# A change to a kernel

A Trainium2 kernel in Tile. Each change is traced through the code before it is run; then its result is given, and at the end why.

## The inputs

From the reference program:

~~~python
D_MODEL = 1024
BATCH = 1
SEQ = 256
DEPTH = 2
CHUNK = 64
D_MIX = D_MODEL
CONV_GROUPS = 8
CONV_GROUP_DIM = 64
W_CONV = CONV_GROUPS * CONV_GROUP_DIM
CONV_K = 3
LRU_HEADS = 8
LRU_HEAD_DIM = 64
W_LRU = LRU_HEADS * LRU_HEAD_DIM
LRU_CONV_K = 4
RG_C = 8.0
D_IN_TOT = 3 * W_CONV + 2 * W_LRU
D_FF = 3584
N_EXPERTS = 8
TOP_K = 2
N_DENSE = (DEPTH + 1) // 2
N_MOE = DEPTH // 2
EPS = 1e-6
kernel_name = "hybrid_shortconv_rglru_moe_trunk"
_drawn_inputs = setup_inputs
def setup_inputs(seed: int = 0) -> dict:
    key = jax.random.key(seed)
    ks = jax.random.split(key, 24)
    f32 = jnp.float32
    nrm = lambda k, shape, fan_in: jax.random.normal(k, shape, f32) * (fan_in ** -0.5)
    u = jax.random.uniform(ks[11], (DEPTH, W_LRU), f32, minval=0.9, maxval=0.999)
    a0 = u ** (1.0 / RG_C)
    lam = jnp.log(a0) - jnp.log1p(-a0)
    return {
        "x": jax.random.normal(ks[0], (BATCH, SEQ, D_MODEL), f32),
        "norm_mix": 1.0 + 0.02 * jax.random.normal(ks[1], (DEPTH, D_MODEL), f32),
        "norm_ffn": 1.0 + 0.02 * jax.random.normal(ks[2], (DEPTH, D_MODEL), f32),
        "norm_final": 1.0 + 0.02 * jax.random.normal(ks[3], (D_MODEL,), f32),
        "w_in": nrm(ks[4], (DEPTH, D_MODEL, D_IN_TOT), D_MODEL),
        "conv_w": nrm(ks[5], (DEPTH, CONV_K, W_CONV), CONV_K),
        "lru_conv_w": nrm(ks[6], (DEPTH, LRU_CONV_K, W_LRU), LRU_CONV_K),
        "lru_conv_b": 0.02 * jax.random.normal(ks[7], (DEPTH, W_LRU), f32),
        "lru_wa": nrm(ks[8], (DEPTH, LRU_HEADS, LRU_HEAD_DIM, LRU_HEAD_DIM), LRU_HEAD_DIM),
        "lru_ba": 0.02 * jax.random.normal(ks[9], (DEPTH, W_LRU), f32),
        "lru_wx": nrm(ks[10], (DEPTH, LRU_HEADS, LRU_HEAD_DIM, LRU_HEAD_DIM), LRU_HEAD_DIM),
        "lru_bx": 0.02 * jax.random.normal(ks[12], (DEPTH, W_LRU), f32),
        "lru_lambda": lam,
        "w_out": nrm(ks[13], (DEPTH, D_MIX, D_MODEL), D_MIX),
        "ffn_w_gate": nrm(ks[14], (N_DENSE, D_MODEL, D_FF), D_MODEL),
        "ffn_w_up": nrm(ks[15], (N_DENSE, D_MODEL, D_FF), D_MODEL),
        "ffn_w_down": nrm(ks[16], (N_DENSE, D_FF, D_MODEL), D_FF),
        "w_router": nrm(ks[17], (N_MOE, D_MODEL, N_EXPERTS), D_MODEL),
        "moe_w_gate": nrm(ks[18], (N_MOE, N_EXPERTS, D_MODEL, D_FF), D_MODEL),
        "moe_w_up": nrm(ks[19], (N_MOE, N_EXPERTS, D_MODEL, D_FF), D_MODEL),
        "moe_w_down": nrm(ks[20], (N_MOE, N_EXPERTS, D_FF, D_MODEL), D_FF),
    }
def setup_inputs(seed=0):
    import zlib
    import numpy as np
    out = dict(_drawn_inputs(seed))
    spreads = {}
    factors = {'norm_final': 8.996, 'lru_ba': 26.99, 'lru_bx': 8.0}
    for name, (base, spread) in spreads.items():
        noise = np.random.default_rng([zlib.crc32(name.encode()), seed]).standard_normal(out[name].shape)
        drawn = base * np.exp(spread * noise) if base else spread * noise
        out[name] = __import__('jax').numpy.asarray(drawn.astype(out[name].dtype))
    for name, factor in factors.items():
        out[name] = (out[name] * factor).astype(out[name].dtype)
    return out
~~~

## The kernel

This version passes the check below. Lines that stand in the diff are not repeated here, as marked.

~~~python
from contextlib import ExitStack
import concourse.bass as bass
import concourse.tile as tile
from concourse import mybir
from concourse._compat import with_exitstack
F32 = mybir.dt.float32
F16 = mybir.dt.float16
I32 = mybir.dt.int32
AF = mybir.ActivationFunctionType
OP = mybir.AluOpType
PSUM = bass.MemoryType.PSUM
P = 128
T = 256
D = 1024
KD = D // P
NE = 8
NG = 14
CAP = 96
EPS = 1e-6
SX = 16.0
SY = 4.0
# ... lines 22 to 29 stand in the diff
                  ("bx", 8), ("lam", 8), ("wr", 64)):
    _SMALL[_name] = (_n, _n + _w)
    _n += _w
NSMALL = _n
@with_exitstack
def trunk(ctx: ExitStack, tc: tile.TileContext, x, w, small, gates, last, out):
    nc = tc.nc
    V, S, PE, G = nc.vector, nc.scalar, nc.tensor, nc.gpsimd
    const = ctx.enter_context(tc.tile_pool(name="const", bufs=1))
    rawp = ctx.enter_context(tc.tile_pool(name="rawp", bufs=RAW))
    spl = ctx.enter_context(tc.tile_pool(name="spl", bufs=SPLIT))
    wk = ctx.enter_context(tc.tile_pool(name="wk", bufs=1))
    pp = ctx.enter_context(tc.tile_pool(name="pp", bufs=4, space=PSUM))
    def t4(n, shape=(P, 4, T), dt=F32, **kw):
        return wk.tile(list(shape), dt, name=n, tag=n, **kw)
    def mm(shape=(P, 2, T), dt=F32):
        return pp.tile(list(shape), dt, name="mm", tag="mm", bufs=4)
    def acc(shape=(P, 2, T), dt=F32):
        return pp.tile(list(shape), dt, name="acc", tag="acc", bufs=4)
    xT = t4("xT", (P, KD, T))
    for k in range(0, KD, 2):
        nc.sync.dma_start(xT[:, k:k + 2], x[:, k:k + 2])
    sm = const.tile([P, NSMALL], F32, name="sm")
    nc.sync.dma_start(sm, small)
    par = {n: sm[:, a:b] for n, (a, b) in _SMALL.items()}
    raw, parts = {}, {}
    state = {"loaded": 0, "split": 0}
    NT = w.shape[0]
    def load(upto):
# ... lines 59 to 71 stand in the diff
            i = state["split"]
            load(i + 1)
# ... lines 74 to 82 stand in the diff
    identf = const.tile([P, P], F32, name="identf")
    V.tensor_scalar(identf, jp, 0.0, None, op0=OP.is_equal)
    onesf = const.tile([P, 1], F32, name="onesf")
    V.memset(onesf, 1.0)
    nsp = const.tile([P, 8], F32, name="nsp")
    psp = const.tile([P, 8], F32, name="psp")
    lws = const.tile([P, 32], F32, name="lws")
    wrg = const.tile([P, KD, NE], F32, name="wrg")
    def constants():
        lam = par["lam"]
        lt = const.tile([P, 6, 8], F32, name="lt")
        V.tensor_scalar(lt[:, 0], lam, -1.0, None, op0=OP.mult)
        V.tensor_tensor(lt[:, 1], lam, lt[:, 0], op=OP.min)
        S.activation(lt[:, 2], lt[:, 1], AF.Exp)
        V.tensor_scalar(lt[:, 3], lt[:, 2], 2.0, None, op0=OP.add)
        V.reciprocal(lt[:, 3], lt[:, 3])
        V.tensor_tensor(lt[:, 2], lt[:, 2], lt[:, 3], op=OP.mult)
        V.tensor_tensor(lt[:, 3], lt[:, 2], lt[:, 2], op=OP.mult)
        V.tensor_scalar(lt[:, 4], lt[:, 3], 1.0 / 17.0, None, op0=OP.mult)
        for k in range(7, 0, -1):
            V.scalar_tensor_tensor(lt[:, 4], lt[:, 4], 1.0 / (2 * k + 1), lt[:, 3], op0=OP.add, op1=OP.mult)
        V.scalar_tensor_tensor(lt[:, 4], lt[:, 4], 1.0, lt[:, 2], op0=OP.add, op1=OP.mult)
        V.tensor_scalar(lt[:, 5], lt[:, 0], 0.0, 4.0, op0=OP.max, op1=OP.mult)
        V.scalar_tensor_tensor(psp, lt[:, 4], 8.0, lt[:, 5], op0=OP.mult, op1=OP.add)
        V.scalar_tensor_tensor(psp, lt[:, 4], 8.0, psp, op0=OP.mult, op1=OP.add)
        V.scalar_tensor_tensor(psp, lt[:, 5], 1.0, psp, op0=OP.mult, op1=OP.add)
        V.tensor_scalar(nsp, psp, -1.0, None, op0=OP.mult)
        V.tensor_tensor(wrg, par["wr"].rearrange("p (k e) -> p k e", k=KD),
                        par["nf"][:, 8:16, None].to_broadcast([P, KD, NE]), op=OP.mult)
    nrm = {}
    def squares(ssq, sqs):
# ... lines 114 to 124 stand in the diff
        S.activation(sd, sd, AF.Sqrt)
        V.reciprocal(r, sd)
        return r, sd
    def spread(cols, o):
        for c in range(2):
            PE.transpose(o[:, c * P:(c + 1) * P], cols[:, c:c + 1].to_broadcast([P, P]), identf)
    def limited(sd):
        sdl = wk.tile([P, 2], F32, name="sdl", bufs=2)
        rl = wk.tile([P, 2], F32, name="rl", bufs=2)
        V.tensor_scalar(sdl, sd, 1.0 / (8.0 * SX), None, op0=OP.max)
        V.reciprocal(rl, sdl)
        o = mm((P, T))
        spread(rl, o)
        rs = wk.tile([P, T], F32, name="rs", bufs=2)
# ... lines 139 to 158 stand in the diff
        for k in range(KD):
            chunk(h, k, gcol, o)
        nrm["rr"] = None
        return h, sd
    def residual(accs, gcol):
        sqs = [t4("uc"), t4("r")]
        h = t4("h", (P, 2, KD, T), F16)
        for d in range(KD):
            V.scalar_tensor_tensor(xT[:, d], accs[d // 2][:, d % 2], OUT_SCALE, xT[:, d], op0=OP.mult, op1=OP.add)
            chunk(h, d, gcol, nrm["rs"])
            S.activation(sqs[d // 4][:, d % 4], xT[:, d], AF.Square)
        got = {}
# ... lines 171 to 177 stand in the diff
        def finish():
            o = acc((P, T))
            spread(got["q"], o)
            nrm["rr"] = wk.tile([P, T], F32, name="rr", bufs=2)
            S.activation(nrm["rr"], o, AF.Copy)
            return got["sd"]
        return h, sums, finish
# ... lines 185 to 193 stand in the diff
        pos["t"] += n
        return list(range(i, i + n))
    def proj(h, look):
        (i,) = take()
        split(i + 1)
        wt = parts.pop(i)
        o = mm()
        for k in range(KD):
            for c in range(2):
                mm3(o[:, c], wt, slice(k * 256 + c * P, k * 256 + (c + 1) * P), h[:, 0, k], h[:, 1, k],
                    start=(k == 0 and c == 0), stop=(k == KD - 1))
        split(i + 1 + look)
        return o
    def mixer(l, h, sums, finish, later):
        deferred = sums is not None
        cw = par["cw"][:, l * 12:(l + 1) * 12].rearrange("p (j k) -> p j k", j=4)
        lw = (par["lw"] if deferred else lws)[:, l * 16:(l + 1) * 16].rearrange("p (j k) -> p j k", j=4)
        col = lambda n, j: par[n][:, l * 4 + j:l * 4 + j + 1]
        us = [proj(h, 2) for s in range(2)]
        if deferred:
            sums()
        gs = [proj(h, 2)]
        sd = finish()
        rr = nrm["rr"]
        uc = t4("uc")
        for s in range(2):
            o = us[s]
            if rr is not None:
                u = t4(("cs", "a")[s], (P, 2, T))
                V.tensor_tensor(u, o, both(rr), op=OP.mult)
                o = u
            for c in range(2):
                j = 2 * s + c
                S.activation(uc[:, j], o[:, c], AF.Identity, scale=lw[:, j, 3:4], bias=col("lb", j))
                for d in range(1, 4):
                    V.scalar_tensor_tensor(uc[:, j, d:], o[:, c, :T - d], lw[:, j, 3 - d:4 - d], uc[:, j, d:],
                                           op0=OP.mult, op1=OP.add)
        gs.append(proj(h, 2))
        later(sd)
        ge = t4("ge")
        for s in range(2):
            o = gs[s]
            sl = slice(2 * s, 2 * s + 2)
            if rr is not None:
                V.tensor_tensor(ge[:, sl], o, both(rr), op=OP.mult)
                S.activation(ge[:, sl], ge[:, sl], AF.Gelu_apprx_tanh)
            else:
                S.activation(ge[:, sl], o, AF.Gelu_apprx_tanh, scale=IN_SCALE)
# ... lines 242 to 254 stand in the diff
            sl = slice(2 * s, 2 * s + 2)
            if rr is not None:
                V.tensor_tensor(cs[:, sl], o, both(rr2), op=OP.mult)
# ... lines 258 to 263 stand in the diff
            S.activation(th[:, j], r[:, j], AF.Tanh, scale=psp[:, l * 4 + j:l * 4 + j + 1])
        a2 = t4("r")
        S.activation(a2, a, AF.Square)
        V.tensor_tensor(ig, ig, uc, op=OP.mult)
        V.scalar_tensor_tensor(th, a2, 1.0, th, op0=OP.add, op1=OP.mult)
        V.memset(a[:, :, 0:1], 0.0)
        S.activation(th, th, AF.Sqrt)
        c_gate(1)
        V.tensor_tensor(th, th, ig, op=OP.mult)
        flat = lambda t: t.rearrange("p j t -> p (j t)")
        hs = t4("uc")
        V.tensor_tensor_scan(flat(hs), flat(a), flat(th), 0.0, op0=OP.mult, op1=OP.add)
        yb = wk.tile([P, 2, 4, T], F16, name="yb", tag="ge")
        yf = t4("r")
        V.scalar_tensor_tensor(yf, hs, SY, ge, op0=OP.mult, op1=OP.mult)
        S.activation(yb[:, 0], yf, AF.Copy)
        V.tensor_tensor(yb[:, 1], yf, yb[:, 0], op=OP.subtract)
        cv, co = t4("ig"), t4("a")
        for s in range(2):
            o = proj(h, 2)
            V.tensor_tensor(cv[:, 2 * s:2 * s + 2], o, cs[:, 2 * s:2 * s + 2], op=OP.mult)
            for j in (2 * s, 2 * s + 1):
                S.activation(co[:, j], cv[:, j], AF.Copy, scale=cw[:, j, 2:3])
                for d in range(1, 3):
                    V.scalar_tensor_tensor(co[:, j, d:], cv[:, j, :T - d], cw[:, j, 2 - d:3 - d], co[:, j, d:],
                                           op0=OP.mult, op1=OP.add)
            if rr is not None:
                V.tensor_tensor(co[:, 2 * s:2 * s + 2], co[:, 2 * s:2 * s + 2], both(rr), op=OP.mult)
        ya = t4("th")
        yc = wk.tile([P, 2, 4, T], F16, name="yc", tag="cs")
        b_scale = SY if rr is not None else SY * IN_SCALE
        for s in range(2):
            o = proj(h, 2)
            sl = slice(2 * s, 2 * s + 2)
            V.scalar_tensor_tensor(ya[:, sl], o, b_scale, co[:, sl], op0=OP.mult, op1=OP.mult)
            S.activation(yc[:, 0, sl], ya[:, sl], AF.Copy)
            V.tensor_tensor(yc[:, 1, sl], ya[:, sl], yc[:, 0, sl], op=OP.subtract)
        accs = [acc() for _ in range(4)]
        for n, kk in enumerate((4, 6, 0, 2)):
            (i,) = take()
            split(i + 1)
            wt = parts.pop(i)
            order = [(q, d) for q in range(2) for d in range(KD)]
            if n == 3:
                order = [(q, d) for d in range(KD) for q in range(2)]
            for q, d in order:
                y, k = (yb, kk + q - 4) if kk >= 4 else (yc, kk + q)
                mm3(accs[d // 2][:, d % 2], wt, slice(q * D + d * P, q * D + (d + 1) * P), y[:, 0, k], y[:, 1, k],
                    start=(n == 0 and q == 0 and d % 2 == 0), stop=(n == 3 and q == 1))
            split(i + 3)
        return accs
    def gate_up(ig, iu, h, n, between=None):
        if isinstance(iu, int):
            split(iu + 1)
        wts = [parts.pop(ig), parts.pop(iu)]
        if 4 * n <= 512:
            banks = [mm((P, 2, 2, n))]
            o = [[banks[0][:, a, c] for c in range(2)] for a in range(2)]
            first = {(0, 0)}
        else:
            banks = [mm((P, 2, n)) for _ in range(2)]
            o = [[banks[c][:, a] for c in range(2)] for a in range(2)]
            first = {(0, 0), (0, 1)}
        for a in range(2):
            for k in range(KD):
                for c in range(2):
                    mm3(o[a][c], wts[a], slice(k * 256 + c * P, k * 256 + (c + 1) * P), h(0, k), h(1, k),
                        start=(k == 0 and (a, c) in first), stop=(k == KD - 1))
# ... lines 332 to 349 stand in the diff
            V.tensor_tensor(hd[:, 1, sl], hf, hd[:, 0, sl], op=OP.subtract)
        return hd
    def ffn(l, h, sums, finish, later):
        hh = lambda part, k: h[:, part, k]
        accs = []
        def down(g, i, hd):
            split(i + 1)
            wt = parts.pop(i)
            if g == 0:
                accs.extend(acc() for _ in range(4))
            order = [(c, d) for c in range(2) for d in range(KD)]
            if g == NG - 1:
                order = [(c, d) for d in range(KD) for c in range(2)]
# ... lines 363 to 368 stand in the diff
            banks = gate_up(ig, iu, hh, T, finish if g == 1 else None)
            split(idn + 1 + 3)
            if g == 0:
                sums()
# ... lines 373 to 381 stand in the diff
        while waiting:
            down(*waiting.pop(0))
        return accs
    def moe(l, accs):
        base = pos["t"]
        gcol = par["nf"][:, l * 8:(l + 1) * 8]
        B = lambda n, *s, dt=F32: wk.tile([P, *s], dt, name=n)
        half = D // 2
# ... lines 390 to 413 stand in the diff
        V.tensor_tensor(above, lj, le, op=OP.is_gt)
        V.tensor_tensor(same, lj, le, op=OP.is_equal)
        V.tensor_tensor(same, same, earlier[:, None].to_broadcast([P, 2, NE, NE]), op=OP.mult)
        V.tensor_tensor(above, above, same, op=OP.add)
        rk, sel = B("rk", 2, NE), B("sel", 2, NE)
        V.tensor_reduce(rk, above, axis=mybir.AxisListType.X, op=OP.add)
        V.tensor_scalar(sel, rk, 2.0, None, op0=OP.is_lt)
        cnt = mm((P, 2, NE))
        PE.matmul(cnt[:, 0], upto, sel[:, 0], start=True, stop=True, skip_group_check=True)
        PE.matmul(cnt[:, 1], onesq, sel[:, 0], start=False, stop=False, skip_group_check=True)
        PE.matmul(cnt[:, 1], upto, sel[:, 1], start=False, stop=True, skip_group_check=True)
        slot = B("slot", 2, NE)
        V.tensor_tensor(slot, cnt, sel, op=OP.mult)
        rS = B("rS", 2)
        V.tensor_tensor(rS, ss[:, 0], ss[:, 1], op=OP.add)
        V.tensor_scalar(rS, rS, 1.0 / (D * SX * SX), EPS / (SX * SX), op0=OP.mult, op1=OP.add)
        S.activation(rS, rS, AF.Sqrt)
        V.reciprocal(rS, rS)
        def gather(e):
            oh = wk.tile([P, 2, CAP], F32, name="oh", tag="rs", bufs=2)
# ... lines 434 to 448 stand in the diff
            return he
        hes = {0: gather(0)}
        mx, ex, sv = B("mx", 2), B("ex", 2, NE), B("sv", 2)
        V.tensor_reduce(mx, lg, axis=mybir.AxisListType.X, op=OP.max)
        V.tensor_tensor(ex, lg, mx[:, :, None].to_broadcast([P, 2, NE]), op=OP.subtract)
        for c in range(2):
            V.tensor_scalar(ex[:, c], ex[:, c], rS[:, c:c + 1], 1.0 / SX, op0=OP.mult, op1=OP.mult)
        S.activation(ex, ex, AF.Exp)
        V.tensor_tensor(ex, ex, sel, op=OP.mult)
        V.tensor_reduce(sv, ex, axis=mybir.AxisListType.X, op=OP.add)
        V.reciprocal(sv, sv)
        comb = B("comb", 2, NE)
        V.tensor_tensor(comb, ex, sv[:, :, None].to_broadcast([P, 2, NE]), op=OP.mult)
        most, mx1, mxi = B("most", NE), B("mx1", 1), B("mxi", 1, dt=I32)
        total = mm((P, NE))
        for c in range(2):
            PE.matmul(total, onesq, sel[:, c], start=(c == 0), stop=(c == 1))
        V.tensor_copy(most, total)
        V.tensor_reduce(mx1, most, axis=mybir.AxisListType.X, op=OP.max)
        V.tensor_copy(mxi, mx1)
        sgt = {}
# ... lines 470 to 476 stand in the diff
            S.activation(sgt[e], o, AF.Copy)
        steps = [(e, g) for e in range(NE) for g in range(NG)]
        eaccs = {}
        yt = t4("xT", (P, 2, D))
        def down(e, g, i, hd):
            split(i + 1)
            wt = parts.pop(i)
            if g == 0:
                eaccs[e] = [acc((CAP, half)) for _ in range(2)]
# ... lines 486 to 496 stand in the diff
        def combine(e, ye):
            for c in range(2):
                for q in range(2):
                    o = mm((P, half))
                    sl = slice(q * half, (q + 1) * half)
                    PE.matmul(o, sgt[e][:, c * P:(c + 1) * P], ye[:, sl], start=True, stop=True)
                    V.tensor_tensor(yt[:, c, sl], o, (xt if e == 0 else yt)[:, c, sl], op=OP.add)
        before, ready = None, None
        for e, g in steps:
            ig, iu, idn = take(3)
            he = hes[e]
            banks = gate_up(ig, iu, lambda part, k: he[:, k, part], CAP)
            split(idn + 1 + 3)
            if g == 3:
# ... lines 511 to 517 stand in the diff
            if before is not None:
                down(*before)
# ... lines 520 to 525 stand in the diff
        with tc.If(longest > CAP):
# ... lines 527 to 535 stand in the diff
                    PE.matmul(o, xt[:, c, k * P:(k + 1) * P], dg, start=True, stop=True)
                    cs = slice(c * P, (c + 1) * P)
                    S.activation(h[:, 0, k, cs], o, AF.Copy, scale=gcol[:, k:k + 1])
                    V.scalar_tensor_tensor(h[:, 1, k, cs], o, gcol[:, k:k + 1], h[:, 0, k, cs], op0=OP.mult,
                                           op1=OP.subtract)
            hh = lambda part, k: h[:, part, k]
            for e in range(NE):
                with tc.For_i(0, NG, 1) as g:
                    for n in range(3):
                        r = rawp.tile([P, 2048], F32, name="raw")
                        at = g * 3 + (base + e * NG * 3 + n)
# ... lines 547 to 553 stand in the diff
                            o = mm((P, half))
# ... lines 555 to 561 stand in the diff
                                                   op1=OP.add)
        return yt
    def routing_constants():
        V.tensor_scalar(upto, jp, 0.0, None, op0=OP.is_ge)
        V.memset(onesq, 1.0)
        G.iota(earlier, pattern=[[1, NE], [-1, NE]], base=0, channel_multiplier=0, allow_small_or_imprecise_dtypes=True)
        V.tensor_scalar(earlier, earlier, 0.0, None, op0=OP.is_gt)
        G.iota(iota1, pattern=[[1, CAP]], base=1, channel_multiplier=0, allow_small_or_imprecise_dtypes=True)
    upto = const.tile([P, P], F32, name="upto")
    onesq = const.tile([P, P], F32, name="onesq")
    earlier = const.tile([P, NE, NE], F32, name="earlier")
    iota1 = const.tile([P, CAP], F32, name="iota1")
    nm, nf = par["nm"], par["nf"]
    h, sd = first_norm(nm[:, 0:8])
    V.tensor_scalar(lws, par["lw"], IN_SCALE, None, op0=OP.mult)
    def later0(sd):
        constants()
        limited(sd)
    accs = mixer(0, h, None, lambda: sd, later0)
    h, sums, finish = residual(accs, nf[:, 0:8])
    def later1():
        routing_constants()
# ... lines 584 to 605 stand in the diff
    tiles = []
    def mix(l):
        a = w_in[l].reshape(KD, P, 5, 2, 256)[:, :, [3, 4, 0, 2, 1]]
        tiles.append(a.transpose(2, 3, 1, 0, 4).reshape(10, P, 2048))
        b = w_out[l].reshape(4, 2, P, D)[[2, 3, 0, 1]]
        tiles.append(b.transpose(0, 2, 1, 3).reshape(4, P, 2048))
    def swiglu(wg, wu, wd):
        n = wg.shape[0]
        a = [m.reshape(n, KD, P, NG, 256).transpose(0, 3, 2, 1, 4).reshape(n, NG, 1, P, 2048) for m in (wg, wu)]
        a.append(wd.reshape(n, NG, 2, P, D).transpose(0, 1, 3, 2, 4).reshape(n, NG, 1, P, 2048))
        tiles.append(np.concatenate(a, axis=2).reshape(n * NG * 3, P, 2048))
    mix(0)
    swiglu(f("ffn_w_gate"), f("ffn_w_up"), f("ffn_w_down"))
    mix(1)
    swiglu(f("moe_w_gate")[0], f("moe_w_up")[0], f("moe_w_down")[0])
    return np.concatenate(tiles, axis=0)
def _layout(np, inputs):
    a = lambda n: np.asarray(inputs[n])
    cols = lambda m: m.reshape(-1, P).T
    conv = lambda m: m.reshape(2, -1, 4, P).transpose(3, 0, 2, 1).reshape(P, -1)
    small = np.concatenate([
        cols(a("norm_mix")), cols(a("norm_ffn")), cols(a("norm_final")), conv(a("conv_w")), conv(a("lru_conv_w")),
        cols(a("lru_conv_b")), cols(a("lru_ba")), cols(a("lru_bx")), cols(a("lru_lambda")),
        a("w_router")[0].reshape(KD, P, NE).transpose(1, 0, 2).reshape(P, -1),
    ], axis=1)
    gates = np.zeros((P, 2, 2, 4, P), a("lru_wa").dtype)
    for n, name in enumerate(("lru_wa", "lru_wx")):
        m = a(name).reshape(2, 4, 2, 64, 64)
        for s in range(2):
            gates[s * 64:(s + 1) * 64, :, n, :, s * 64:(s + 1) * 64] = m[:, :, s].transpose(2, 0, 1, 3)
    x = a("x")[0].reshape(T, KD, P).transpose(2, 1, 0)
    return {"x": x, "w": _stream(np, inputs), "small": small, "gates": gates, "last": a("norm_final")}
def kernel(**inputs):
    import numpy as np
    import concourse.bacc as bacc
    from concourse.bass_utils import run_bass_kernel_spmd
    nc = bacc.Bacc("TRN2", target_bir_lowering=False, num_devices=1)
    arrays, args = {}, []
    for name, v in _layout(np, inputs).items():
        v = np.ascontiguousarray(v)
        arrays[f"in_{name}"] = v
        args.append(nc.dram_tensor(f"in_{name}", v.shape, mybir.dt.from_np(v.dtype), kind="ExternalInput").ap())
    args.append(nc.dram_tensor("out_0", (T, D), F32, kind="ExternalOutput").ap())
    with tile.TileContext(nc) as tc:
        trunk(tc, *args)
    r = run_bass_kernel_spmd(nc, [arrays], core_ids=[0])
    return r.results[0]["out_0"].reshape(1, T, D)
~~~

## The check

Each version is built for the chip and then run in the instruction-level simulator with its race detector on. The run must end, and the outputs must be finite and agree with the reference within bounds. A version can fail by a data race, a semaphore race, a deadlock, NaN or inf, wrong values, a read of memory that it has not written, or a refusal by the build. The simulator fills memory that was never written with NaN and refuses most reads of bytes that still belong to an earlier tile. Tile gives a tile its slot at its first write; tiles of one tag take their slots in the order in which the code first writes them, while other ready work may be reordered; a deadlock over slots is found when the kernel is built.

## Change 1, to the kernel above

~~~diff
--- before.py
+++ after.py
@@ -22,8 +22,10 @@
 SW = 256.0
 IN_SCALE = 1.0 / (SX * SW)
 OUT_SCALE = 1.0 / (SY * SW)
-RAW = 8
-SPLIT = 8
+RAW = 9
+SPLIT = 9
+MOE = 28 + 3 * NG
+SPARE = (("gw", "ig"), ("th", "cs"))
 _SMALL = {}
 _n = 0
 for _name, _w in (("nm", 16), ("nf", 16), ("nl", 8), ("cw", 24), ("lw", 32), ("lb", 8), ("ba", 8),
@@ -59,13 +61,23 @@
         while state["loaded"] < min(upto, NT):
             i = state["loaded"]
             t = rawp.tile([P, 2048], F32, name="raw")
-            nc.sync.dma_start(t, w[i])
+            for sl in pieces(i):
+                nc.sync.dma_start(t[:, sl], w[i][:, sl])
             raw[i] = t
             state["loaded"] += 1
+    def pieces(i):
+        n = 2 if i in (0, NT - 1) else 1
+        return [slice(j * 2048 // n, (j + 1) * 2048 // n) for j in range(n)]
     def split_tile(i, r):
-        hl = spl.tile([P, 2, 2048], F16, name="hl")
-        S.activation(hl[:, 0], r, AF.Copy, scale=SW)
-        V.scalar_tensor_tensor(hl[:, 1], r, SW, hl[:, 0], op0=OP.mult, op1=OP.subtract)
+        at = (i - MOE) % (SPLIT + len(SPARE)) - SPLIT if isinstance(i, int) and i >= MOE else -1
+        if at >= 0:
+            hl = [wk.tile([P, 2048], F16, name=f"part{j}", tag=SPARE[at][j]) for j in range(2)]
+        else:
+            t = spl.tile([P, 2, 2048], F16, name="hl")
+            hl = [t[:, 0], t[:, 1]]
+        for sl in pieces(i):
+            S.activation(hl[0][:, sl], r[:, sl], AF.Copy, scale=SW)
+            V.scalar_tensor_tensor(hl[1][:, sl], r[:, sl], SW, hl[0][:, sl], op0=OP.mult, op1=OP.subtract)
         parts[i] = hl
     def split(upto):
         while state["split"] < min(upto, NT):
@@ -74,9 +86,12 @@
             split_tile(i, raw.pop(i))
             state["split"] += 1
             load(i + 1 + RAW)
+    def gate_weights(l):
+        t = t4("gw", (P, 2, 4, P))
+        nc.sync.dma_start(t, gates[:, l])
+        return t
     load(4)
-    gw = t4("gw", (P, 2, 2, 4, P))
-    nc.sync.dma_start(gw, gates)
+    gw = {0: gate_weights(0)}
     load(RAW)
     jp = const.tile([P, P], I32, name="jp")
     G.iota(jp, pattern=[[1, P]], base=0, channel_multiplier=-1)
@@ -114,11 +129,12 @@
         V.tensor_tensor(sqs[0], sqs[0], sqs[1], op=OP.add)
         V.tensor_tensor(sqs[0][:, 0:2], sqs[0][:, 0:2], sqs[0][:, 2:4], op=OP.add)
         V.tensor_tensor(ssq, sqs[0][:, 0], sqs[0][:, 1], op=OP.add)
-    def rows(ssq):
+    def rows(sqs):
         ms = acc((P, 2))
-        for c in range(2):
-            PE.matmul(ms[:, c:c + 1], ssq[:, c * P:(c + 1) * P], onesf, start=(c == 0), stop=(c == 1),
-                      skip_group_check=True)
+        for n, sq in enumerate(sqs):
+            for c in range(2):
+                PE.matmul(ms[:, c:c + 1], sq[:, c * P:(c + 1) * P], onesf, start=(n == 0 and c == 0),
+                          stop=(n == len(sqs) - 1), skip_group_check=True)
         sd = wk.tile([P, 2], F32, name="sd", bufs=2)
         r = wk.tile([P, 2], F32, name="rn", bufs=2)
         V.tensor_scalar(sd, ms, 1.0 / (D * SX * SX), EPS / (SX * SX), op0=OP.mult, op1=OP.add)
@@ -139,20 +155,15 @@
         S.activation(rs, o, AF.Copy)
         nrm["rs"], nrm["sdl"] = rs, sdl
     def chunk(h, k, gcol, scale):
-        xs = wk.tile([P, T], F32, name="xs", bufs=3)
+        xs = wk.tile([P, T], F32, name="xs", bufs=2)
         V.scalar_tensor_tensor(xs, xT[:, k], gcol[:, k:k + 1], scale, op0=OP.mult, op1=OP.mult)
         S.activation(h[:, 0, k], xs, AF.Copy)
         V.tensor_tensor(h[:, 1, k], xs, h[:, 0, k], op=OP.subtract)
     def first_norm(gcol):
         sqs = [t4("uc"), t4("ge")]
-        ssq = wk.tile([P, T], F32, name="ssq")
         for k in range(KD):
             S.activation(sqs[k // 4][:, k % 4], xT[:, k], AF.Square)
-            if k == 1:
-                V.tensor_tensor(ssq, sqs[0][:, 0], sqs[0][:, 1], op=OP.add)
-            elif k > 1:
-                V.tensor_tensor(ssq, ssq, sqs[k // 4][:, k % 4], op=OP.add)
-        r, sd = rows(ssq)
+        r, sd = rows([sqs[k // 4][:, k % 4] for k in range(KD)])
         o = mm((P, T))
         spread(r, o)
         h = t4("h", (P, 2, KD, T), F16)
@@ -171,7 +182,7 @@
         def sums():
             ssq = wk.tile([P, T], F32, name="ssq")
             squares(ssq, sqs)
-            r, sd = rows(ssq)
+            r, sd = rows([ssq])
             q = wk.tile([P, 2], F32, name="q", bufs=2)
             V.scalar_tensor_tensor(q, r, IN_SCALE, nrm["sdl"], op0=OP.mult, op1=OP.mult)
             got["q"], got["sd"] = q, sd
@@ -185,9 +196,9 @@
     def both(row):
         return row[:, None, :].to_broadcast([P, 2, T])
     def mm3(o, wt, cols, a_hi, a_lo, start, stop):
-        PE.matmul(o, wt[:, 0, cols], a_hi, start=start, stop=False, skip_group_check=True)
-        PE.matmul(o, wt[:, 0, cols], a_lo, start=False, stop=False, skip_group_check=True)
-        PE.matmul(o, wt[:, 1, cols], a_hi, start=False, stop=stop, skip_group_check=True)
+        PE.matmul(o, wt[0][:, cols], a_hi, start=start, stop=False, skip_group_check=True)
+        PE.matmul(o, wt[0][:, cols], a_lo, start=False, stop=False, skip_group_check=True)
+        PE.matmul(o, wt[1][:, cols], a_hi, start=False, stop=stop, skip_group_check=True)
     pos = {"t": 0}
     def take(n=1):
         i = pos["t"]
@@ -242,13 +253,6 @@
         if rr is not None:
             rr2 = wk.tile([P, T], F32, name="rr2")
             V.tensor_tensor(rr2, rr, rr, op=OP.mult)
-        r, ig = t4("r"), t4("ig")
-        for j in range(4):
-            o = mm()
-            for a in range(2):
-                PE.matmul(o[:, a], gw[:, l, a, j], uc[:, j], start=(a == 0), stop=True, skip_group_check=True)
-            S.activation(r[:, j], o[:, 0], AF.Sigmoid, bias=col("ba", j))
-            S.activation(ig[:, j], o[:, 1], AF.Sigmoid, bias=col("bx", j))
         cs = t4("cs")
         def c_gate(s):
             o = proj(h, 2)
@@ -258,6 +262,13 @@
             else:
                 S.activation(cs[:, sl], o, AF.Copy, scale=IN_SCALE * IN_SCALE)
         c_gate(0)
+        r, ig = t4("r"), t4("ig")
+        for j in range(4):
+            o = mm()
+            for a in range(2):
+                PE.matmul(o[:, a], gw[l][:, a, j], uc[:, j], start=(a == 0), stop=True, skip_group_check=True)
+            S.activation(r[:, j], o[:, 0], AF.Sigmoid, bias=col("ba", j))
+            S.activation(ig[:, j], o[:, 1], AF.Sigmoid, bias=col("bx", j))
         a, th = t4("a"), t4("th")
         for j in range(4):
             S.activation(a[:, j], r[:, j], AF.Exp, scale=nsp[:, l * 4 + j:l * 4 + j + 1])
@@ -332,18 +343,17 @@
             if a == 0 and between is not None:
                 between()
         return banks
-    def hidden(banks, n, rr=None):
-        hd = wk.tile([P, 2, 2, n], F16, name="hd", tag="hd", bufs=3)
+    def hidden(banks, n, hd, rr=None, tags=("ssq", "rr2")):
         for b, bank in enumerate(banks):
-            shape = list(bank.shape[:1]) + list(bank.shape[2:])
-            scale = IN_SCALE
             if rr is not None:
                 gu = wk.tile([P, 2, T], F32, name="gu", tag=("uc", "ge")[b])
                 V.tensor_tensor(gu, bank, both(rr), op=OP.mult)
-                bank, scale = gu, 1.0
-            sg = wk.tile(shape, F32, name="sg", tag="sg", bufs=2)
+                bank, scale, sg, hf = gu, 1.0, gu[:, 0], gu[:, 1]
+            else:
+                shape = list(bank.shape[:1]) + list(bank.shape[2:])
+                scale = IN_SCALE
+                sg, hf = [wk.tile(shape, F32, name=f"sg{i}", tag=t) for i, t in enumerate(tags)]
             S.activation(sg, bank[:, 0], AF.Silu, scale=scale)
-            hf = wk.tile(shape, F32, name="hf", tag="hf", bufs=2)
             V.scalar_tensor_tensor(hf, bank[:, 1], scale * SY, sg, op0=OP.mult, op1=OP.mult)
             sl = slice(0, 2) if len(banks) == 1 else b
             S.activation(hd[:, 0, sl], hf, AF.Copy)
@@ -363,6 +373,8 @@
             for c, d in order:
                 mm3(accs[d // 2][:, d % 2], wt, slice(c * D + d * P, c * D + (d + 1) * P), hd[:, 0, c], hd[:, 1, c],
                     start=(g == 0 and c == 0 and d % 2 == 0), stop=(g == NG - 1 and c == 1))
+        def space(g):
+            return wk.tile([P, 2, 2, T], F16, name="hd", tag=("cs", "a", "th")[g % 3])
         waiting = []
         for g in range(NG):
             ig, iu, idn = take(3)
@@ -373,9 +385,9 @@
                 held = (banks, idn)
                 continue
             if g == 1:
-                waiting.append((0, held[1], hidden(held[0], T, nrm["rr"])))
+                waiting.append((0, held[1], hidden(held[0], T, space(0), nrm["rr"])))
                 later()
-            hd = hidden(banks, T, nrm["rr"])
+            hd = hidden(banks, T, space(g), nrm["rr"])
             waiting.append((g, idn, hd))
             if 0 < g < NG - 1:
                 down(*waiting.pop(0))
@@ -390,24 +402,24 @@
         xt = wk.tile([P, 2, D], F32, name="xt", tag="h")
         logit = mm((P, 2, NE))
         ss = B("ss", 2, 2)
-        tr = {}
         for d in range(KD):
             V.scalar_tensor_tensor(xT[:, d], accs[d // 2][:, d % 2], OUT_SCALE, xT[:, d], op0=OP.mult, op1=OP.add)
             for c in range(2):
                 PE.matmul(logit[:, c], xT[:, d, c * P:(c + 1) * P], wrg[:, d], start=(d == 0 and c == 0),
                           stop=(d == KD - 1), skip_group_check=True)
-            if d % 4 == 0:
-                tr = {c: acc((P, half)) for c in range(2)}
-            for c in range(2):
-                PE.transpose(tr[c][:, d % 4 * P:(d % 4 + 1) * P], xT[:, d, c * P:(c + 1) * P], identf)
-            if d % 4 == 3:
-                q = d // 4
-                for c in range(2):
-                    S.activation(xt[:, c, q * half:(q + 1) * half], tr[c], AF.Copy)
-                    junk = t4(("cs", "th")[c], (P, half))
-                    S.activation(junk, xt[:, c, q * half:(q + 1) * half], AF.Square, accum_out=ss[:, q, c:c + 1])
         lg = B("lg", 2, NE)
         V.tensor_copy(lg, logit)
+        for q in range(2):
+            for c in range(2):
+                tr = acc((P, half))
+                for z in range(4):
+                    PE.transpose(tr[:, z * P:(z + 1) * P], xT[:, 4 * q + z, c * P:(c + 1) * P], identf)
+                junk = t4(("uc", "ge")[c], (P, half))
+                S.activation(junk, tr, AF.Square, accum_out=ss[:, q, c:c + 1])
+                if q == 0:
+                    V.tensor_copy(xt[:, c, q * half:(q + 1) * half], tr)
+                else:
+                    S.activation(xt[:, c, q * half:(q + 1) * half], tr, AF.Copy)
         above, same = B("above", 2, NE, NE), B("same", 2, NE, NE)
         lj = lg[:, :, None, :].to_broadcast([P, 2, NE, NE])
         le = lg[:, :, :, None].to_broadcast([P, 2, NE, NE])
@@ -434,15 +446,15 @@
             for c in range(2):
                 V.tensor_scalar(oh[:, c], iota1, slot[:, c, e:e + 1], rS[:, c:c + 1], op0=OP.is_equal, op1=OP.mult)
             he = wk.tile([P, KD, 2, CAP], F16, name="he", tag=("uc", "ge")[e % 2])
-            for q in range(2):
-                o = mm((P, 4, CAP))
-                for z in range(4):
-                    k = 4 * q + z
+            for q in range(4):
+                o = mm((P, 2, CAP))
+                for z in range(2):
+                    k = 2 * q + z
                     for c in range(2):
                         PE.matmul(o[:, z], xt[:, c, k * P:(k + 1) * P], oh[:, c], start=(z == 0 and c == 0),
                                   stop=(c == 1), skip_group_check=True)
-                for z in range(4):
-                    k = 4 * q + z
+                for z in range(2):
+                    k = 2 * q + z
                     S.activation(he[:, k, 0], o[:, z], AF.Copy, scale=gcol[:, k:k + 1])
                     V.scalar_tensor_tensor(he[:, k, 1], o[:, z], gcol[:, k:k + 1], he[:, k, 0], op0=OP.mult,
                                            op1=OP.subtract)
@@ -470,7 +482,7 @@
         def scatter_weights(e):
             o = mm((CAP, T))
             for c in range(2):
-                sg = wk.tile([P, CAP], F32, name="sgw", tag="xs", bufs=3)
+                sg = wk.tile([P, CAP], F32, name="sgw", bufs=2)
                 V.tensor_scalar(sg, iota1, slot[:, c, e:e + 1], comb[:, c, e:e + 1], op0=OP.is_equal, op1=OP.mult)
                 PE.transpose(o[:, c * P:(c + 1) * P], sg, identf)
             sgt[e] = wk.tile([CAP, T], F32, name="sgt", tag="rr", bufs=2)
@@ -486,11 +498,11 @@
             for c in range(2):
                 for part, wpart in ((0, 0), (0, 1), (1, 0)):
                     for q in range(2):
-                        PE.matmul(eaccs[e][q], hd[:, part, c], wt[:, wpart, c * D + q * half:c * D + (q + 1) * half],
+                        PE.matmul(eaccs[e][q], hd[:, part, c], wt[wpart][:, c * D + q * half:c * D + (q + 1) * half],
                                   start=(g == 0 and c == 0 and part == 0 and wpart == 0),
                                   stop=(g == NG - 1 and c == 1 and part == 1), skip_group_check=True)
         def evacuate(e):
-            ye = wk.tile([CAP, D], F32, name="ye", tag=("r", "ig")[e % 2])
+            ye = wk.tile([CAP, D], F32, name="ye", tag="r")
             for q in range(2):
                 S.activation(ye[:, q * half:(q + 1) * half], eaccs[e][q], AF.Copy, scale=OUT_SCALE)
             return ye
@@ -511,7 +523,7 @@
                 scatter_weights(e)
             if g == 11 and e + 1 < NE:
                 hes[e + 1] = gather(e + 1)
-            hd = hidden(banks, CAP)
+            hd = hidden(banks, CAP, wk.tile([P, 2, 2, CAP], F16, name="hdm", tag="xs", bufs=2))
             if ready is not None:
                 combine(*ready)
                 ready = None
@@ -520,6 +532,9 @@
                 if before[1] == NG - 1:
                     ready = (before[0], evacuate(before[0]))
             before = (e, g, idn, hd)
+        ready = B("ready", 1)
+        V.tensor_scalar(ready, before[3][:, 1, 1, 0:1], 0.0, 1.0, op0=OP.mult, op1=OP.add)
+        S.activation(ready, ready, AF.Sqrt)
         down(*before)
         combine(NE - 1, evacuate(NE - 1))
         longest = nc.values_load(mxi[0:1, 0:1], min_val=0, max_val=T)
@@ -527,9 +542,9 @@
             over = B("over", 2, NE)
             V.tensor_scalar(over, slot, float(CAP), OUT_SCALE, op0=OP.is_gt, op1=OP.mult)
             V.tensor_tensor(over, over, comb, op=OP.mult)
-            h = wk.tile([P, 2, KD, T], F16, name="hall", tag="gw")
-            for c in range(2):
-                dg = t4("th", (P, P))
+            h = spl.tile([P, 2, KD, T], F16, name="hall", tag="hl")
+            for c in range(2):
+                dg = t4("uc", (P, P))
                 V.tensor_scalar(dg, identf, rS[:, c:c + 1], None, op0=OP.mult)
                 for k in range(KD):
                     o = mm((P, P))
@@ -547,7 +562,7 @@
                         nc.sync.dma_start(r, w[bass.ds(at, 1)].rearrange("o p c -> (o p) c"))
                         split_tile(("spill", n), r)
                     banks = gate_up(("spill", 0), ("spill", 1), hh, T)
-                    hd = hidden(banks, T)
+                    hd = hidden(banks, T, wk.tile([P, 2, 2, T], F16, name="hds", tag="a"), tags=("uc", "ge"))
                     wt = parts.pop(("spill", 2))
                     for c in range(2):
                         for q in range(2):
@@ -555,7 +570,7 @@
                             for z in range(2):
                                 for n, (part, wpart) in enumerate(((0, 0), (0, 1), (1, 0))):
                                     PE.matmul(o, hd[:, part, z, c * P:(c + 1) * P],
-                                              wt[:, wpart, z * D + q * half:z * D + (q + 1) * half],
+                                              wt[wpart][:, z * D + q * half:z * D + (q + 1) * half],
                                               start=(z == 0 and n == 0), stop=(z == 1 and n == 2))
                             sl = slice(q * half, (q + 1) * half)
                             V.scalar_tensor_tensor(yt[:, c, sl], o, over[:, c, e:e + 1], yt[:, c, sl], op0=OP.mult,
@@ -584,22 +599,29 @@
         limited(nrm["sd1"])
     def finish1():
         nrm["sd1"] = finish()
+    gw[1] = gate_weights(1)
     accs = ffn(0, h, sums, finish1, later1)
     h, sums, finish = residual(accs, nm[:, 8:16])
     accs = mixer(1, h, sums, finish, lambda sd: None)
     gl = t4("a", (P, D))
     nc.sync.dma_start(gl, last.partition_broadcast(P))
     yt = moe(1, accs)
+    half = D // 2
+    fs = wk.tile([P, 2, 2], F32, name="fs")
+    fr = wk.tile([P, 2], F32, name="fr")
     for c in range(2):
-        junk = t4(("cs", "th")[c], (P, D))
-        fs = wk.tile([P, 1], F32, name="fs", bufs=2)
-        S.activation(junk, yt[:, c], AF.Square, accum_out=fs)
-        V.tensor_scalar(fs, fs, 1.0 / D, EPS, op0=OP.mult, op1=OP.add)
-        S.activation(fs, fs, AF.Sqrt)
-        V.reciprocal(fs, fs)
+        for q in range(2):
+            junk = t4(("cs", "th")[q], (P, half))
+            S.activation(junk, yt[:, c, q * half:(q + 1) * half], AF.Square, accum_out=fs[:, c, q:q + 1])
+        V.tensor_tensor(fr[:, c:c + 1], fs[:, c, 0:1], fs[:, c, 1:2], op=OP.add)
+        V.tensor_scalar(fr[:, c:c + 1], fr[:, c:c + 1], 1.0 / D, EPS, op0=OP.mult, op1=OP.add)
+        S.activation(fr[:, c:c + 1], fr[:, c:c + 1], AF.Sqrt)
+        V.reciprocal(fr[:, c:c + 1], fr[:, c:c + 1])
         ot = t4(("uc", "ge")[c], (P, D))
-        V.scalar_tensor_tensor(ot, yt[:, c], fs, gl, op0=OP.mult, op1=OP.mult)
-        nc.sync.dma_start(out[c * P:(c + 1) * P], ot)
+        for q in range(2):
+            sl = slice(q * half, (q + 1) * half)
+            V.scalar_tensor_tensor(ot[:, sl], yt[:, c, sl], fr[:, c:c + 1], gl[:, sl], op0=OP.mult, op1=OP.mult)
+            nc.sync.dma_start(out[c * P:(c + 1) * P, sl], ot[:, sl])
 def _stream(np, inputs):
     f = lambda n: np.ascontiguousarray(inputs[n], dtype=None)
     w_in, w_out = f("w_in"), f("w_out")
~~~

### Trace

1. The hunks, in order.
 - RAW and SPLIT go from 8 to 9; `MOE = 28 + 3 * NG` = 70; `SPARE` names tags gw, ig, th, cs.
 - `load`, `pieces`, `split_tile`: tiles 0 and NT-1 move in halves; some MoE tiles split into two `wk` tiles; `parts[i]` becomes a list.
 - `gate_weights(l)`: tag gw shrinks from 8 KiB to 4 KiB, one tile per layer.
 - `rows(sqs)`: accumulates over a list, in an acc bank.
 - `chunk`: xs goes from 3 bufs to 2. `first_norm`: no running sum.
 - `mm3`: indexes a list. `mixer`: `c_gate(0)` moves before the r and ig gates.
 - `hidden`: the caller supplies hd; sg and hf take tags, default ssq and rr2.
 - `ffn`: hd in cs, a, th by g % 3.
 - `moe` head: transposes moved after the logits; junk in uc and ge.
 - `gather`: four PSUM tiles instead of two. sgw has its own tag; ye only in r; hdm in xs; a small `ready` tile.
 - Spill branch: hall in `spl` tag hl, dg in uc, hds in tag a, sg and hf in uc and ge.
 - Tail: gw[1] loaded before `ffn`; the final norm by halves.

2. Space, in bytes per partition. rawp 9 × 8192 = 73728, spl the same: 147456. Tags xT and h at 8192 each: 16384. Tags gw, uc, ge, r, ig, th, cs, a at 4096: 32768. ssq 1024, rs 2048, rr 2048, rr2 1024, xs 2048, sgw 768: 8960. const: sm 768, jp, identf, upto and onesq 2048, earlier 256, iota1 384, wrg 256, lt 192, lws 128, onesf, nsp and psp 96: 4128. Small wk tiles with 32-byte padding: above and same 1024; seven of 64 bytes 448; ten of 32 bytes 320; sd, rn, sdl, rl, q twice each 320: 2112. Sum 211808. The Trainium skill's SBUF page gives about 208 KiB usable on trn2, 212992 bytes. It fits by about 1.2 KB, so only a thin margin remains.

3. `pieces`: tiles 0 and 405 give slices 0:1024 and 1024:2048; the rest one slice of 2048. For the key `("spill", n)`, `i in (0, NT - 1)` is false, so one full slice. Every byte of each raw and part tile is written before a matmul reads it.

4. Spare placement. Stream: 14 mixer tiles, 42 ffn, 14 mixer, so MoE begins at 70, equal to MOE. `(i - 70) % 11 - 9` is at least 0 first for i = 79 (gw, ig) and 80 (th, cs). Is anything live there? The mixer's last `split(i+3)` with i = 69 reaches tile 71. In `moe`, g = 0 reaches 75, g = 1 reaches 78, g = 2 calls `split(82)`. By then gw[1], cv (ig), ya (th) and yc (cs) have had their last readers in the mixer. Within `moe`, ye now lies in r and junk in uc and ge, so these four tags hold nothing else. The next pair, 90 and 91, comes at a later step, after matmuls on 79 and 80 were issued in steps g = 3 (79 is its iu? ig = 79, iu = 80). Those are popped in that step's `gate_up`. No cycle.

5. gw: gw[0] is read by mixer 0's gate matmuls; gw[1] is first written after `residual` for layer 0, so the single slot passes on. `gw[l][:, a, j]` matches the shape `(P, 2, 4, P)`, and `gates[:, l]` supplies it.

6. `rows` over eight squares: bank ms, start only at n = 0, c = 0; column 1's first write finds its bits cleared by that start and overwrites, as the PSUM page describes. Later writes add. The value equals the former sum.

7. `mixer`: moving `c_gate(0)` keeps the take order us, us, gs, gs, c, c. The tile cs is new after u's last read; uc is complete before the gates. mm tiles in flight stay within four because us have been read by then.

8. `ffn`: hd at g uses cs, a, th. `hidden` for g = 0 and g = 1 precedes `down(0)`; at g = 2, th is free while cs has been consumed; at g = 3, cs is reused after `down` of 0. At most two or three are live, on three tags. gu in uc and ge: sqs in uc was consumed by `sums()` at g = 0. `nrm["rr"]` is set by `finish` in `gate_up` at g = 1, before the first `hidden`.

9. `moe` head: each tr takes an acc bank after all four accs were read by the eight residual additions, so the four acc slots come free. ScalarE and VectorE read the same tr; both are reads of one bank of a PSUM tile, which Tile serializes. ss is written in all four cells. xt is complete before `gather`.

10. `hidden` for CAP: one bank of shape [P,2,2,96]; sg and hf are [P,2,96], 768 bytes, inside ssq and rr2. hdm is 768 bytes in xs with two slots: hd of step g and of `before`. In order, `down(*before)` at step g follows the write of hd g, so two live suffices.

11. Spill branch: hall needs 8192 bytes, as hl does. It stays live through the expert loops beside three spill tiles; nine slots, drawn from a free pool, leave room. dg in uc follows he of expert 6, finished. sg (uc) and hf (ge) follow dg and he of expert 7. Fine so far.

12. The remaining operand there: `hidden(banks, T, wk.tile([P, 2, 2, T], F16, name="hds", tag="a"), tags=("uc", "ge"))`. Who owns tag a at that point? `t4` gives `tag=n`, and `wk` has `bufs=1`, so a has one slot. Before the call stand `gl = t4("a", (P, D))` and `nc.sync.dma_start(gl, last.partition_broadcast(P))`; then `yt = moe(1, accs)`. So gl's first write precedes hds's, and gl takes the slot once co of mixer 1 is done.

13. When is gl released? Its readers are `V.scalar_tensor_tensor(ot[:, sl], yt[:, c, sl], fr[:, c:c + 1], gl[:, sl], ...)`, after `moe` returns. Those also read yt, which the spill branch writes with `V.scalar_tensor_tensor(yt[:, c, sl], o, over[...], yt[:, c, sl], ...)`, where o is a matmul of hd, the hds tile. So hds waits for gl's release, gl's release waits for the final multiply, and that waits for yt, which needs hds.

14. Could reordering escape it? Tiles of one tag are first written in code order, so gl stays ahead of hds. Could the branch be skipped because `longest` is small? The `tc.If` and its body are traced and given slots at build whatever the runtime value. Before the change, the spill `hidden` used its own tag hd, so no such wait existed. The cycle stands.

15. Tail: fs cells are all written by `accum_out`, fr per column; junk in cs and th follows the last spare tiles. `ready` reads the last hd and rebinds a name no longer needed. No further fault.

16. Weighing: the space sum closes narrowly, and the spare tags close by their last readers. The one fault that holds on every schedule is the slot cycle between gl and hds on tag a, met while the kernel is built. The forecast is a deadlock found by the build.

Verdict before the run: it deadlocks (chance of passing: 4 in 100).

### Result

The version deadlocked.

~~~text
DeadlockException: Deadlock detected!
Tile hds_20086 (needed by I-19888, BassTileConditionalBlock from kernel.py::541) is waiting for a slot of tag 'a' of pool 'wk' (bufs=1); all of that tag's slots are held by a_4529.
If the tiles on a line above must be live at the same time, raise bufs= for their tag or give some of them another tag.
  line 671, in kernel: with tile.TileContext(nc) as tc:
~~~

## Trying a fix

Steps 12 to 14 found this fault: `hds_20086` is the spill tile, `a_4529` is `gl`, and `bufs=1` is `wk`'s count; I-19888 is the conditional block itself. The repair needs a tag with no owner there; `ig` is free after tile 398 and never claimed again.

~~~diff
--- before.py
+++ after.py
@@ -563,5 +563,5 @@
                         split_tile(("spill", n), r)
                     banks = gate_up(("spill", 0), ("spill", 1), hh, T)
-                    hd = hidden(banks, T, wk.tile([P, 2, 2, T], F16, name="hds", tag="a"), tags=("uc", "ge"))
+                    hd = hidden(banks, T, wk.tile([P, 2, 2, T], F16, name="hds", tag="ig"), tags=("uc", "ge"))
                     wt = parts.pop(("spill", 2))
                     for c in range(2):
~~~

Tile 398 puts its second part in `ig`, and its matmuls precede the branch without needing anything from it. So `hds` gets the slot while `gl` keeps `a`. The 2048 bytes fit the 4096-byte slot, so the space total stays. One slot serves one `hds` per loop pass. The remaining risk is a later fault that the build had not reached, such as a value error or a race in the other hunks; a pass is likely. Chance of passing: 87 in 100.

The patched version passed the check.

The pass confirms that the cycle on tag `a` is gone; the patched version was not run on a chip. The patch cures the fault: `hds` now waits for its slot only on the earlier uses of `ig`, while `gl` keeps its slot and its early load. It gives up no part of the change. Whether the inputs enter the spill branch at run time is not shown; if they do not, the pass does not test the values computed there.

## Why change 1 failed

The deciding rule is that a tile holds its slot until its last use, and that a conditional block needs its slots when the kernel is built, whatever the runtime count. Here the last use of `gl` also reads `yt`, which the block writes, so the slot could not come free before the block. The printed `bufs=1` and the message show that `gl` held the only slot. Before the change, the spill branch's hidden tile lay in tag `hd`, which had three buffers and never held `gl`, so it did not wait for `gl`'s slot.

On a chip. The build stops while the instructions are being ordered, so no program exists and nothing reaches a chip.

The trace in hindsight. The forecast of a deadlock was right, and steps 12 to 14 decided it.

To carry over. When a tile is moved to a shared tag, check the tiles of that tag that are first written before it. If they hold all the slots and their last uses need a result that depends on the moved tile, the build deadlocks. A tile inside a conditional block is no exception, since the block needs its slots even if its condition is false at run time.
